# A change to a kernel

A Trainium2 kernel in raw Bass. Each change is traced through the code before it is run; then its result is given, and at the end why.

## The inputs

From the reference program:

~~~python
D_MODEL = 1024
BATCH = 1
SEQ = 512
DEPTH = 2
D_RNN = 1024
RNN_BLOCKS = 16
RNN_BLOCK = D_RNN // RNN_BLOCKS
CONV_WIDTH = 4
LRU_C = 8.0
N_HEADS = 16
QK_NOPE = 64
QK_ROPE = 32
V_HEAD = 64
Q_LORA = 384
KV_LORA = 256
ROPE_THETA = 10000.0
Q_BLOCK = 128
D_MIX = N_HEADS * V_HEAD
IN_WIDTH = 2 * D_RNN + Q_LORA + KV_LORA + QK_ROPE + 2 * D_MIX
D_FF = 3 * D_MODEL
FFN_CONV_WIDTH = 3
ALPHA = (2 * DEPTH) ** 0.25
BETA = (8 * DEPTH) ** -0.25
EPS = 1e-6
NEG_INF = -1e30
HY_WIDTH = D_MODEL // 4
HY_GROUPS = 4
ATT_WIDTH = D_MODEL // 2
ATT_HEADS = 4
ATT_HEAD_DIM = ATT_WIDTH // (2 * ATT_HEADS)
POOL_WINDOWS = (2, 4, 8, 16)
POOL_WIDTH = D_MODEL - HY_WIDTH - ATT_WIDTH
POOL_GROUP = POOL_WIDTH // len(POOL_WINDOWS)
IN_WIDTH_2 = 3 * HY_WIDTH + 3 * ATT_WIDTH + POOL_WIDTH
ROPE_THETA_2 = 500000.0
ROPE_DIM = ATT_HEAD_DIM // 4
HY_EMB = 33
HY_BANDS = (HY_EMB - 1) // 2
HY_FILTER_HIDDEN = 64
HY_DECAY_TARGET = 1e-2
HY_FAST_DECAY = 0.3
HY_SLOW_DECAY = 1.5
HY_SHIFT = 0.0
def setup_inputs(seed=0):
    out = dict(first_inputs(seed))
    for name, value in second_inputs(seed + 1).items():
        if name != "x":
            out[name + "_2"] = value
    return out
def setup_inputs(seed=0):
    import zlib
    import numpy as np
    out = dict(_drawn_inputs(seed))
    spreads = {}
    factors = {'gx_b': 8.0,
     'ga_b': 27.099,
     'q_norm_g': 8.0,
     'kv_norm_g': 8.0,
     'ffn_conv_b': 3.672,
     'hy_conv_b_2': 3.948,
     'hy_fb1_2': 6.194,
     'hy_freq1_2': 5.392,
     'hy_fb2_2': 4.656,
     'hy_freq2_2': 5.101,
     'att_lq1_2': 7.924,
     'att_lk1_2': 5.522,
     'att_lk2_2': 11.13,
     'att_subln_g_2': 3.466,
     'pool_b_2': 7.706,
     'pool_scale_2': 4.454,
     'moe_bgc_2': 7.952,
     'moe_bgf_2': 25.298,
     'ple_bg_2': 26.165,
     'att_lq2_2': 4.401}
    for name, (base, spread) in spreads.items():
        noise = np.random.default_rng([zlib.crc32(name.encode()), seed]).standard_normal(out[name].shape)
        drawn = base * np.exp(spread * noise) if base else spread * noise
        out[name] = jnp.asarray(drawn.astype(out[name].dtype))
    for name, factor in factors.items():
        out[name] = (out[name] * factor).astype(out[name].dtype)
    return out
~~~

## The kernel

This version passes the check below. Parts that the changes do not touch are left out, as marked.

~~~python
from contextlib import ExitStack
import numpy as np
import concourse.bass as bass
from concourse import mybir
F32 = mybir.dt.float32
F32R = mybir.dt.float32r
I32 = mybir.dt.int32
ALU = mybir.AluOpType
ACT = mybir.ActivationFunctionType
AXX = mybir.AxisListType.X
ds = bass.ds
P = 128
S = 512
D = 1024
# ... lines 15 to 59 left out
    at, out = 0, {}
# ... lines 61 to 67 left out
CST, NCST = columns([("ident", P), ("mask", P), ("invf", 1), ("sign", 1)])
class Count:
    def __init__(self, sem):
        self.sem, self.n, self.off = sem, 0, 0
# ... lines 72 to 92 left out
    def at(self, name, kb, shape, dt=F32):
        size = int(np.prod(shape[1:])) * 4
        off = self.base + int(kb * 1024)
        assert off + size <= self.end, (name, off + size - self.end)
        return self.nc.alloc_sbuf_tensor_at(name, shape, dt, offset=off)
class Shared:
    def __init__(self, nc, mem, ps):
        self.ps = ps
# ... lines 101 to 109 left out
        self.tk = mem.at("tk_1", 207.125, [P, 6, 4])
# ... lines 111 to 114 left out
def split_unit(g, nc, sem, sh, slot, split_slot, n, apart=None):
# ... lines 116 to 164 left out
def unit_products(pe, nc, sem, sh, xh, xl, bank, n, parity, first=True, last=True, ready=None, order=range(8), apart=None):
    pe.wait_ge(sem["w_split"], n + 1)
    wh, wl = apart or (sh.wh[:, parity, :, :], sh.wl[:, parity, :, :])
    for k in order:
        if ready is not None and k in ready:
            pe.wait_ge(sem[ready[k][0]], ready[k][1])
        mm = three(nc, bank, wh[:, k, :], wl[:, k, :], xh[:, k, :], xl[:, k, :],
                   first and k == order[0], last and k == order[-1])
    mm.then_inc(sem["unit_done"], 1)
def two_units(pe, nc, sem, sh, xh, xl, banks, n, parity, ready, order=tuple(range(C8)), at_first=1):
    pe.wait_ge(sem["w_split"], n + 2)
    for i, k in enumerate(order):
        pe.wait_ge(sem["x_ready"], ready + max(i + 1, at_first))
        for j in range(2):
            u = (parity + j) % 2
            mm = three(nc, banks[j], sh.wh[:, u, k, :], sh.wl[:, u, k, :], xh[:, k, :], xl[:, k, :],
                       i == 0, i == C8 - 1, skip_group_check=True)
# ... lines 182 to 184 left out
    def at(name, value):
        return value + layer * per_layer[name]
    return at
def shifted_norm(nc, sem, sh, r, z0, x0, t0, ident, ones_c, ones_d, eps, eps_copy, gain, shift, sqb, sqa, za, tk, of_x):
    ps, z, xh, xl = sh.ps, sh.z, sh.xh, sh.xl
# ... lines 190 to 192 left out
    delta, square, var, std, rstd, part = (tk[:, n, :] for n in range(6))
    class Tensor:
# ... lines 195 to 197 left out
        def sums(self, pe, filling=lambda step: None):
# ... lines 199 to 202 left out
            def every_channel(out, src):
                for j in range(4):
                    mm = nc.tensor.matmul(out[:, j * P:j * P + P], src[:, j:j + 1].to_broadcast([P, P]), ident, start=True, stop=True)
# ... lines 206 to 298 left out
                nc.scalar.activation(z[:, k, :], z[:, k, :], ACT.Identity, scale=gain(k), bias=shift(k)).then_inc(sem["xa_ready"], 1)
# ... lines 300 to 310 left out
                g.wait_ge(sem["xa_ready"], x0 + k + 1)
                nc.gpsimd.tensor_tensor(xl[:, k, :], z[:, k, :], xh[:, k, :], ALU.subtract).then_inc(sem["x_ready"], 1)
    return Tensor(), Vector(), Scalar(), Pool()
def entry_sums(nc, sem, sh, r, x0, ident, ones_d, bias, shift_b, eps, sqb, sqa, tk):
    ps, z = sh.ps, sh.z
    ps_bias, ps_sums, ps_sq, ps_sq7, ps_delta = ps[:, 7, 256:256 + C8], ps[:, 1, 0:4 * C8], ps[:, 3, 0:4], ps[:, 2, 0:4], ps[:, 4, :]
    delta, square, var, std, rstd, part = (tk[:, n, :] for n in range(6))
    class Tensor:
        def mean_bias(self, pe):
            nc.tensor.matmul(ps_bias, ones_d, bias, start=True, stop=True).then_inc(sem["bias_mm"], 1)
        def sums(self, pe):
# ... lines 322 to 326 left out
                pe.wait_ge(sem["xa_ready"], x0 + k + 1)
# ... lines 328 to 334 left out
            for j in range(4):
                nc.tensor.matmul(ps_delta[:, j * P:j * P + P], delta[:, j:j + 1].to_broadcast([P, P]), ident, start=True, stop=True)
# ... lines 337 to 357 left out
                act.wait_ge(sem["xa_ready"], x0 + k + 1)
# ... lines 359 to 365 left out
                                         ).then_inc(sem["xa_ready"], 1)
# ... lines 367 to 380 left out
def entry_norm(nc, sem, sh, ident, par, g0, b0, tk):
    ps, z, xh, xl = sh.ps, sh.z, sh.xh, sh.xl
    ps_delta, ps_rstd, rstd = ps[:, 4, :], ps[:, 5, :], tk[:, 4, :]
    def tensor(pe):
        for j in range(4):
            mm = nc.tensor.matmul(ps_rstd[:, j * P:j * P + P], rstd[:, j:j + 1].to_broadcast([P, P]), ident, start=True, stop=True)
        mm.then_inc(sem["in_rstd"], 1)
    def vector(dve, do):
        V = nc.vector
# ... lines 390 to 401 left out
            nc.scalar.activation(z[:, k, :], z[:, k, :], ACT.Identity, scale=g, bias=b).then_inc(sem["xa_ready"], 1)
    def pool(g):
        for k in range(C8):
            g.wait_ge(sem["xa_ready"], k + 1)
# ... lines 406 to 418 left out
def first_block(nc, mem, sh, d_x, d_pos, d_cst, d_w, d_gw, d_par, d_par2):
    with ExitStack() as ctx:
        ps, xh, xl = sh.ps, sh.xh, sh.xl
        at = mem.at
# ... lines 423 to 453 left out
        cst, ones_d, eps, par2, tk, apart_next = sh.cst, sh.ones_d, sh.eps, sh.par2, sh.tk, sh.apart
# ... lines 455 to 474 left out
        sem, sem_range = sems(nc, ctx, names)
# ... lines 476 to 479 left out
        def col(layer, name, k=0):
# ... lines 481 to 501 left out
        ident = cst[:, CST["ident"][0]:CST["ident"][0] + P]
        mask = cst[:, CST["mask"][0]:CST["mask"][0] + P]
        norms = [shifted_norm(nc, sem, sh, 2 * layer + n, (2 * layer + n) * C8, (2 * layer + n) * C8, layer * C8, ident, ones_c[:, :],
                              ones_d[:, :], eps[:, 3:4], eps[:, 2:3],
                              lambda k, layer=layer, n=n: col(layer, f"ln{n + 1}_g", k), lambda k, layer=layer, n=n: col(layer, f"ln{n + 1}_b", k),
                              sqb, sqa[:, :], za[:, :], tk, n == 1) for layer in range(DEPTH) for n in range(2)]
        ln2_b = PAR1["ln2_b"][0]
        entry = entry_sums(nc, sem, sh, 2 * DEPTH, (2 * DEPTH - 1) * C8, ident, ones_d[:, :], pars[DEPTH - 1][:, ln2_b:ln2_b + C8],
                           shift_b[:, :], eps[:, 0:1], sqb, sqa[:, :], tk)
        pos = at("pos", 196, [P, S], I32)
        with nc.Block() as block:
# ... lines 513 to 584 left out
            def _(pe):
                pe.sem_inc(sem["unit_done"], SPLIT)
                for layer in range(DEPTH):
# ... lines 588 to 675 left out
                    def turn(h):
# ... lines 677 to 681 left out
                        for bank, blocks in ((3, (0, 1)), (4, (3,)), (5, (2,))):
                            if bank == 5 and h >= 2 and h % 2 == 0:
                                pe.wait_ge(sem["y_taken"], at("y_taken", h // 2))
                            for b in blocks:
                                for j in range(b + 1):
                                    mm = nc.tensor.transpose(ps[:, bank, PT_AT[b] + j * P:PT_AT[b] + j * P + P],
                                                             pb[:, h % 2, PB_AT[b] + j * P:PB_AT[b] + j * P + P], ident)
# ... lines 689 to 696 left out
                    def turn_out(p):
                        pe.wait_ge(sem["o_ready"], at("o_ready", 2 * p + 2))
                        for b in range(4):
                            mm = nc.tensor.transpose(ps[:, 5, b * P:b * P + P], osb[:, b, :], ident)
# ... lines 701 to 803 left out
            def _(act):
# ... lines 805 to 813 left out
                for layer in range(DEPTH):
# ... lines 815 to 883 left out
                    def expo(h):
                        for i, b in enumerate(ORDER):
                            act.wait_ge(sem["nmax_ready"], at("nmax_ready", 4 * h + (i + 1 if i < 2 else 4)))
                            n, c = (b + 1) * P, h % 4 * 4 + b
                            nc.scalar.activation(pb[:, h % 2, PB_AT[b]:PB_AT[b] + n], ps[:, SCORE_BANK[b], SCORE_AT[b]:SCORE_AT[b] + n],
                                                 ACT.Exp, bias=small[:, 1, c:c + 1], accum_out=small[:, 2, c:c + 1]
# ... lines 890 to 1145 left out
                    def do(ins):
                        step.step(dve, ins)
# ... lines 1148 to 1216 left out
CST2, NCST2 = columns([("ident", P), ("perm", P), ("out_g", C8), ("out_b", C8)])
# ... lines 1218 to 1223 left out
PER2 = {"w_split": U2, "unit_done": U2, "z_ready": C8, "x_ready": 2 * C8, "xa_ready": 2 * C8, "par_in2": 16, "tab_in": 32,
# ... lines 1225 to 1236 left out
        "zt_mm": 4, "zt_taken": 4, "tk_mean": 4, "tk_sq": 4, "tk_std": 4, "tk_norm": 4, "xt_mm": 8, "pg_sig": C8, "pp_done": C8, "pt_hi": 4, "pt_lo": 4,
# ... lines 1238 to 1240 left out
        **{f"yg_in{c}": 32 for c in range(4)}}
def second_block(nc, mem, sh, sems_before, d_cst, d_tab, d_w, first_unit, d_par, d_p, d_pw, d_rt, d_eu, d_ed, xrows, ypicks, out):
    with ExitStack() as ctx:
        ps, z, xh, xl = sh.ps, sh.z, sh.xh, sh.xl
# ... lines 1245 to 1271 left out
        yg = at_("yg", 80, [P, 8, D])
# ... lines 1273 to 1285 left out
        apart, par, ones_d, eps, tk1 = sh.apart, sh.par2, sh.ones_d, sh.eps, sh.tk
# ... lines 1287 to 1290 left out
        earlier = at_("earlier", 154.75, [P, 5 * EXPERTS])
# ... lines 1292 to 1302 left out
        tk = at_("tk", 192, [P, 5, 4])
# ... lines 1304 to 1326 left out
        names = (STREAM_SEMS + LN_SEMS + SHIFT_SEMS + ["par_in2", "cst_in2", "tab_in", "trig_in", "p_in", "proj_evac2", "cos_done", "ot_taken", "hy_tap",
# ... lines 1328 to 1335 left out
                 "dn_half", "dn_mm", "y_lo", "y_hi", "y_out0", "y_out1", "yg_in0", "yg_in1", "yg_in2", "yg_in3", "zt_mm", "zt_taken",
                 "tk_mean", "tk_sq", "tk_std", "tk_norm", "xt_mm", "pg_sig", "pp_done", "pt_hi", "pt_lo", "pq_mm", "pq_evac", "stored", "in_rstd", "in_rows", "consts"])
        sem, sem_range = sems(nc, ctx, names)
# ... lines 1339 to 1346 left out
        ident = con("ident")
# ... lines 1348 to 1359 left out
        LAST_FIRST = (6, 7, 0, 1, 2, 3, 4, 5)
        entry = entry_norm(nc, sem, sh, sh.cst[:, 0:P], par, PAR2["in_g"][0], PAR2["in_b"][0], tk1)
        norms = [shifted_norm(nc, sem, sh, layer, (1 + layer) * C8, (1 + 2 * layer) * C8, layer * C8, ident, ones_c[:, :], ones_d[:, :],
# ... lines 1363 to 1365 left out
        with nc.Block() as block:
            @block.sync
            def _(sp):
                for layer in range(DEPTH):
# ... lines 1370 to 1418 left out
                    for c in range(4):
                        for q in range(2):
                            row = (4 * q + c) * P
                            sp.dma_start(yg[:, 2 * c + q, :], ypicks[row:row + P, :]).then_inc(sem[f"yg_in{c}"], 16)
                for i, k in enumerate(LAST_FIRST):
# ... lines 1424 to 1467 left out
                    g.wait_ge(sem["xrow_out"], at("xrow_out", 16 * 4))
                    def gather_rows(j):
                        if j >= 2:
                            g.wait_ge(sem["xgt_mm"], at("xgt_mm", j - 1))
                        nc.gpsimd.indirect_dma_start(xg[:, j % 2, :], None, xrows[:, :],
                                                     bass.IndirectOffsetOnAxis(ap=idx[:, j:j + 1], axis=0),
                                                     bounds_check=S - 1, oob_is_err=False).then_inc(sem[f"xg_in{j % 2}"], 16)
                    def spare_up(j):
                        k, last = j - EXPERTS, (layer + 1) * ROWS_E - 1
                        g.wait_ge(sem["up_mm"], at("up_mm", UP_PARTS * (j - EW_BUFS + 1)))
                        if k >= 2:
                            g.wait_ge(sem[f"es_up{k % 2}"], at(f"es_up{k % 2}", 16 * (k // 2)))
                        nc.gpsimd.indirect_dma_start(ew[:, j % EW_BUFS, 0:EW_UP], None, d_eu[:, :],
                                                     bass.IndirectOffsetOnAxis(ap=spare[:, k:k + 1], axis=0),
                                                     bounds_check=last, oob_is_err=False).then_inc(sem[f"es_up{k % 2}"], 16)
                    def spare_down(j):
                        k, last = j - EXPERTS, (layer + 1) * ROWS_E - 1
                        g.wait_ge(sem["dn_mm"], at("dn_mm", j - EW_BUFS + 1))
                        if k >= 2:
                            g.wait_ge(sem[f"es_dn{k % 2}"], at(f"es_dn{k % 2}", 16 * (k // 2)))
                        nc.gpsimd.indirect_dma_start(ew[:, j % EW_BUFS, EW_UP:], None, d_ed[:, :],
                                                     bass.IndirectOffsetOnAxis(ap=spare[:, k:k + 1], axis=0),
                                                     bounds_check=last, oob_is_err=False).then_inc(sem[f"es_dn{k % 2}"], 16)
                    def scatter_rows(j):
                        g.wait_ge(sem["y_lo"], at("y_lo", j + 1))
                        g.wait_ge(sem["y_hi"], at("y_hi", j + 1))
                        nc.gpsimd.indirect_dma_start(ypicks[:, :], bass.IndirectOffsetOnAxis(ap=dst[:, j:j + 1], axis=0),
                                                     (y_b if j % 2 else y_a)[:, :], None,
                                                     bounds_check=PICKS - 1, oob_is_err=False).then_inc(sem[f"y_out{j % 2}"], 16)
                    gather_rows(0)
                    gather_rows(1)
                    gather_rows(2)
                    for j in range(TILES):
                        if layer + 1 < DEPTH and j in NEXT_AT:
                            n = u0 + U2 + NEXT_AT.index(j)
                            split_units(g, nc, sem, sh, n, n + 1)
                        if EXPERTS <= j + EW_BUFS < TILES:
                            spare_up(j + EW_BUFS)
                        if j + 3 < TILES:
                            gather_rows(j + 3)
                        if EXPERTS <= j + EW_BUFS - 1 < TILES:
                            spare_down(j + EW_BUFS - 1)
                        if j:
                            scatter_rows(j - 1)
                    scatter_rows(TILES - 1)
                    if layer + 1 < DEPTH:
                        g.wait_ge(sem["dn_mm"], at("dn_mm", TILES))
                        split_apart(g, nc, sem, sh, u0 + U2 + SPLIT, apart)
                for n in range(2):
                    g.wait_ge(sem[f"xg_in{n}"], DEPTH * PER2[f"xg_in{n}"])
                    g.wait_ge(sem[f"y_out{n}"], DEPTH * PER2[f"y_out{n}"])
                    g.wait_ge(sem[f"es_up{n}"], DEPTH * PER2[f"es_up{n}"])
                    g.wait_ge(sem[f"es_dn{n}"], DEPTH * PER2[f"es_dn{n}"])
                nc.gpsimd.dma_reset(sem_range)
            @block.tensor
            def _(pe):
                pe.sem_inc(sem["unit_done"], SPLIT)
                for layer in range(DEPTH):
                    at = counts(layer, PER2)
                    T = nc.tensor
                    def unit(bank, n, parity, rh=xh, rl=xl, **kw):
                        unit_products(pe, nc, sem, sh, rh, rl, bank, at("w_split", n), parity, **kw)
                    def flat(w, n, half):
                        return w[:, n % 2, half * 4:half * 4 + 4, :].rearrange("p a b -> p (a b)")
# ... lines 1532 to 1538 stand in the diff
                            pe.wait_ge(sem["qk_ready"], at("qk_ready", n - 1))
                        T.matmul(ps[:, 4 + n % 2, :], con("perm"), qk[:, n, :], start=True, stop=True
                                 ).then_inc(sem["rot_mm"], 1)
                    def filters(t):
                        if t >= 2:
                            pe.wait_ge(sem["kf_win"], at("kf_win", t - 1))
                        T.matmul(ps[:, 6 + t % 2, :], hid[0:FH, 1, t * P:t * P + P], col("fw3", 0, 2 * HW, FH),
                                 start=True, stop=True).then_inc(sem["filt_mm"], 1)
                    for n in range(2 * AC):
                        if n >= 4:
                            pe.wait_ge(sem["cos_done"], at("cos_done", n - 3))
                        unit(ps[:, n % 4, :], V_QK + n, n % 2, apart=apart if n == 0 else None)
                        if n == 0:
                            pe.wait_ge(sem["par_in2"], at("par_in2", 16))
                            pe.wait_ge(sem["tab_in"], at("tab_in", 32))
                            pe.wait_ge(sem["pool_in"], at("pool_in", PC))
                            T.matmul(ps[0:FH, 6, :], col("fw1", 0, FH, FEMB), emb[0:FEMB, :],
                                     start=True, stop=True).then_inc(sem["f_mm"], 1)
                            pe.wait_ge(sem["lam_prod"], at("lam_prod", 1))
                            pe.wait_ge(sem["consts"], 2)
                            pe.wait_ge(sem["cst_in2"], 16)
                            T.matmul(ps[:, 7, 0:2], ones[:, :], lamt[:, 0:2], start=True, stop=True).then_inc(sem["lam_mm"], 1)
                        else:
                            rotate(n - 1)
                        if n == 3:
                            pe.wait_ge(sem["sine"], at("sine", 1))
                            pe.wait_ge(sem["lam_exp"], at("lam_exp", 1))
                            T.matmul(ps[0:FH, 7, :], col("fw2", 0, FH, FH), hid[0:FH, 0, :], start=True, stop=True
                                     ).then_inc(sem["f_mm"], 1)
                        if n == 2 * AC - 2:
                            pe.wait_ge(sem["sine"], at("sine", 2))
                        if n >= 2 * AC - 2:
                            filters(n - (2 * AC - 2))
                    rotate(2 * AC - 1)
                    pe.wait_ge(sem["cos_done"], at("cos_done", 2 * AC))
                    for q in range(AC):
                        n = V_V + q
                        if q in (1, 2):
                            filters(q + 1)
                        pe.wait_ge(sem["w_split"], at("w_split", n + 1))
                        for kk in range(2):
                            k = 2 * q + kk
                            for t in range(4):
                                tok = slice(t * P, t * P + P)
                                mm = three(nc, ps[:, t, :], xh[:, k, tok], xl[:, k, tok], flat(sh.wh, n, kk), flat(sh.wl, n, kk),
                                           k == 0, k == 7, skip_group_check=True)
                        mm.then_inc(sem["unit_done"], 1)
                    def hyena_unit(j):
                        if j == 0:
                            pe.wait_ge(sem["kf_win"], at("kf_win", 4))
                        if j == 1:
                            pe.wait_ge(sem["norm_raw"], at("norm_raw", 1))
                        if j in (2, 3):
                            pe.wait_ge(sem["hy_ready"], at("hy_ready", j - 1))
                        if j >= HY_EARLY:
                            pe.wait_ge(sem["spec_evac"], at("spec_evac", 2 * NF - 5 + j))
                        unit(ps[:, 6 + j % 2, :], hy_unit(j), hy_unit(j) % 2)
                    def values_out():
                        pe.wait_ge(sem["hy_v"], at("hy_v", HYC))
                        for c in range(HYC):
                            for t in range(4):
                                mm = T.transpose(ps[:, 6 + c, t * P:t * P + P], hy[:, 4 + c, t * P:t * P + P], ident)
                            mm.then_inc(sem["vt_mm"], 1)
                    def spectra(n):
                        u = V_DFT + n // 2
# ... lines 1604 to 1616 left out
                    def inverse(q):
# ... lines 1618 to 1622 left out
                        for kk in range(2):
                            f = 2 * q + kk
                            for c in range(HYC):
                                ch = slice(c * P, c * P + P)
                                mm = three(nc, ps[:, 6 + c, :], ys_h[:, f, ch], ys_l[:, f, ch], flat(sh.wh, n, kk),
                                           flat(sh.wl, n, kk), f == 0, f == 7, skip_group_check=True)
                        mm.then_inc(sem["unit_done"], 1)
                    def scores(n):
# ... lines 1631 to 1635 left out
                        for c in range(2):
                            q, k = stacks[h][c], stacks[h][2 + c]
                            T.matmul(ps[:, 2 * (n % 2) + c, :], q[:, b * P:b * P + P], k[:, :], start=True, stop=False)
                        for c in range(2):
                            q, own, kl = stacks[h][c], slice(64 * c, 64 * c + 64), stacks[h][4]
                            mm = T.matmul(ps[:, 2 * (n % 2) + c, :], q[own, b * P:b * P + P], kl[own, :], start=False, stop=True)
                        mm.then_inc(sem["s_mm2"], 1)
                    def turn(n):
# ... lines 1644 to 1650 left out
                        for j in range(4):
                            mm = T.transpose(ps[:, 4, j * P:j * P + P], pexp[:, n % 2, 0, j * P:j * P + P], ident)
                        mm.then_inc(sem["t_mm2"], 1)
                    def weigh(n):
# ... lines 1655 to 1658 left out
                        for j in range(4):
                            mm = T.matmul(ps[:, 5, 0:P], att[:, n % 2, j * P:j * P + P], v4[:, j, h * P:h * P + P],
                                          start=(j == 0), stop=(j == 3))
                        mm.then_inc(sem["o_mm2"], 1)
                    def turn_out(h):
                        pe.wait_ge(sem["o_nrm"], at("o_nrm", h + 1))
                        pe.wait_ge(sem["at_ready"], at("at_ready", 4 * AHEADS if h == AHEADS - 1 else 4 * h + 7))
                        for b in range(4):
                            mm = T.transpose(ps[:, 4, b * P:b * P + P], osb[:, h % 2, b, :], ident)
# ... lines 1668 to 1673 left out
                    for c in range(HYC):
                        for t in range(4):
                            for w in range(2):
                                mm = T.matmul(ps[:, 7, c:c + 1], filt[:, t, w, c * P:c * P + P], ones[:, 0:1],
                                              start=(t + w == 0), stop=(t == 3 and w == 1), skip_group_check=True)
                    mm.then_inc(sem["norm_mm"], 1)
                    for n in range(PC):
                        pe.wait_ge(sem["pool_y"], at("pool_y", n + 1))
                        T.matmul(ps[:, 4 + n, :], col("poolw", n * P, P), pacc[:, n, 0:S], start=True, stop=True
# ... lines 1683 to 1708 left out
                    for m in range(C8):
                        if m >= 4:
                            pe.wait_ge(sem["z_ready"], at("z_ready", C8 + m - 3))
                        unit(ps[:, (m + 2) % 4, :], V_OUT + m, m % 2, mix_h, mix_l,
                             ready=last_ones if m == 0 else None, order=mix_order)
# ... lines 1714 to 1733 left out
                    def rows_out(n):
# ... lines 1735 to 1737 left out
                        for k in range(4):
                            mm = T.transpose(ps[:, 4 + half, k * P:k * P + P], z[:, half * 4 + k, t * P:t * P + P], ident)
                        mm.then_inc(sem["xrow_mm"], 1)
                    pe.wait_ge(sem["xa_ready"], at("xa_ready", 2 * C8))
# ... lines 1742 to 1744 left out
                    for t in range(4):
                        mm = T.transpose(ps[:, 7, t * 20:t * 20 + 20], logits[:, t * P:t * P + P], ident[0:20, 0:20])
                    mm.then_inc(sem["route_mm"], 1)
                    def rank_picks():
                        pe.wait_ge(sem["picks"], at("picks", 1))
                        pe.wait_ge(sem["rt_in"], at("rt_in", 16))
                        T.matmul(ps[:, 7, P:P + 4 * EXPERTS], rt[:, 0:P], rsc[:, 2, :], start=True, stop=False)
                        T.matmul(ps[:, 7, P:P + 4 * EXPERTS], ones[:, :], earlier[:, 0:4 * EXPERTS], start=False, stop=True)
                        T.matmul(ps[:, 7, 256:256 + EXPERTS], ones[:, :], earlier[:, 4 * EXPERTS:5 * EXPERTS], start=True, stop=True
                                 ).then_inc(sem["rank_mm"], 1)
                    def list_slots():
                        pe.wait_ge(sem["slots"], at("slots", 1))
                        for i in range(8):
                            mm = T.matmul(ps[:, 6, 0:2 * TILES], one_r[:, i, :], slot_rhs[:, i, :, :].rearrange("p a b -> p (a b)"),
# ... lines 1759 to 1770 left out
                    def turn_rows(j):
                        pe.wait_ge(sem[f"xg_in{j % 2}"], at(f"xg_in{j % 2}", 16 * (j // 2 + 1)))
                        if j == 1:
                            pe.wait_ge(sem["pp_done"], at("pp_done", C8))
                        if j:
                            pe.wait_ge(sem["xgt_lo"], at("xgt_lo", 2 * j))
                        for k in range(C8):
                            mm = T.transpose(ps[:, turn_bank(j) + k // 4, k % 4 * P:k % 4 * P + P], xg[:, j % 2, k * P:k * P + P], ident)
                        mm.then_inc(sem["xgt_mm"], 1)
                    pe.wait_ge(sem["pt_lo"], at("pt_lo", 4))
                    pe.wait_ge(sem["pg_sig"], at("pg_sig", C8))
                    for m in range(PLE_EARLY, C8):
                        for k in range(2):
                            n = 2 * (m - PLE_EARLY) + k
                            mm = three(nc, ps[:, m % 4, :], late_wh[:, n, :], late_wl[:, n, :], pT_h[:, k, :], pT_l[:, k, :], k == 0, k == 1)
                        mm.then_inc(sem["pq_mm"], 1)
                        if m == C8 - 2:
                            turn_rows(0)
                    pe.wait_ge(sem["pp_done"], at("pp_done", C8 - 1))
                    def expert_up(j):
                        b = j % EW_BUFS
                        if j >= 2:
                            pe.wait_ge(sem["hact"], at("hact", j - 1))
                        for u in range(UP_PARTS):
                            n = UP_PARTS * j + u
                            if u % 2 == 0:
                                pe.wait_ge(sem["xgt_lo"], at("xgt_lo", 2 * j + u // 2 + 1))
                            pe.wait_ge(sem["e_lo"], at("e_lo", n + 1))
                            for i in range(2):
                                k, part = 2 * u + i, slice(i * S, i * S + S)
                                mm = three(nc, ps[:, 2 + j % 2, :], xgT_h[:, k, :], xgT_l[:, k, :], ew_h[:, n % HI_SLOTS, part],
                                           ew_l[:, b, k * S:k * S + S], k == 0, k == C8 - 1)
                            mm.then_inc(sem["up_mm"], 1)
                    def turn_hidden(j):
                        pe.wait_ge(sem["hact"], at("hact", j + 1))
                        for f in range(EC):
                            mm = T.transpose(ps[:, 4, f * P:f * P + P], hact[:, f * P:f * P + P], ident)
                        mm.then_inc(sem["hactt_mm"], 1)
                    def expert_down(j):
                        b = j % EW_BUFS
                        pe.wait_ge(sem["hactt"], at("hactt", j + 1))
                        if j < EXPERTS:
                            pe.wait_ge(sem[f"ew_dn{b}"], at(f"ew_dn{b}", 16 * (j // EW_BUFS + 1)))
                        else:
                            k = j - EXPERTS
                            pe.wait_ge(sem[f"es_dn{k % 2}"], at(f"es_dn{k % 2}", 16 * (k // 2 + 1)))
                        if j:
                            pe.wait_ge(sem["y_lo"], at("y_lo", j))
                            pe.wait_ge(sem["y_hi"], at("y_hi", j))
                        for half in range(2):
                            for f in range(EC):
                                a_ = EW_UP + f * D + half * S
                                mm = T.matmul(ps[:, 5 + half, :], hactT[:, f, :], ew[:, b, a_:a_ + S], start=(f == 0), stop=(f == EC - 1))
                            mm.then_inc(sem["dn_mm" if half else "dn_half"], 1)
                    for j in range(TILES):
                        expert_up(j)
                        if j:
                            turn_hidden(j - 1)
                        if j + 1 < TILES:
                            turn_rows(j + 1)
                        if j:
                            expert_down(j - 1)
                    turn_hidden(TILES - 1)
                    expert_down(TILES - 1)
                    for c in range(4):
                        if c == 2:
                            pe.wait_ge(sem["y_lo"], at("y_lo", TILES))
# ... lines 1838 to 1844 stand in the diff
                        pe.wait_ge(sem["tk_norm"], at("tk_norm", c + 1))
                        for i, k in enumerate(LAST_FIRST):
                            mm = T.transpose(ps[:, k, c * P:c * P + P], yg[:, 2 * c, k * P:k * P + P], ident)
                            if i % 4 == 3:
                                mm.then_inc(sem["xt_mm"], 1)
            @block.scalar
            def _(act):
                for layer in range(DEPTH):
                    at = counts(layer, PER2)
                    A = nc.scalar.activation
                    if layer == 0:
                        entry[2](act)
                    act.wait_ge(sem["x_ready"], at("x_ready", C8))
                    a, w = TAB["trig"]
                    act.dma_start(trig[:, :, :], d_tab[:, a:a + w].rearrange("p (a n) -> p a n", a=2)).then_inc(sem["trig_in"], 16)
                    a, w = TAB["win"]
                    act.dma_start(win[:, :, :], d_tab[:, a:a + w].rearrange("p (a n) -> p a n", a=4)).then_inc(sem["trig_in"], 16)
                    def hy_tile(j):
                        u = HY_ORDER[j]
                        act.wait_ge(sem["unit_done"], at("unit_done", SPLIT + hy_unit(j) + 1))
                        A(hy[:, u, :], ps[:, 6 + j % 2, :], ACT.Identity, scale=col("hw", 3 * HYC + u), bias=col("hb", u)
                          ).then_inc(sem["hy_tap"], 1)
                    def filter_sin(n):
                        act.wait_ge(sem["angle"], at("angle", n + 1))
                        A(hid[0:FH, n, :], hid[0:FH, n, :], ACT.Sin).then_inc(sem["sine"], 1)
                    act.wait_ge(sem["pool_zero"], at("pool_zero", 1))
                    for n in range(PC):
                        act.wait_ge(sem["unit_done"], at("unit_done", SPLIT + V_POOL + n + 1))
                        A(pool[:, n, PADW:PADW + S], ps[:, 6 + n, :], ACT.Copy).then_inc(sem["pool_in"], 1)
                    for n in range(2 * AC):
                        act.wait_ge(sem["unit_done"], at("unit_done", SPLIT + V_QK + n + 1))
                        A(qk[:, n, :], ps[:, n % 4, :], ACT.Copy, scale=0.125 if n < AC else 1.0).then_inc(sem["proj_evac2"], 1)
                        if n == 1:
                            act.wait_ge(sem["lam_mm"], at("lam_mm", 1))
                            A(lamt[:, 2:4], ps[:, 7, 0:2], ACT.Exp).then_inc(sem["lam_exp"], 1)
                        if n == 2:
                            filter_sin(0)
                        if n == 5:
                            filter_sin(1)
                    def stack_high(h):
                        qa, qb, ka, kb, _ = stacks[h]
                        act.wait_ge(sem["qk_ready"], at("qk_ready", AC + h + 1))
                        if h == 2:
                            act.wait_ge(sem["st_lo"], at("st_lo", 2))
                        if h == 3:
                            act.wait_ge(sem["st_lo"], at("st_lo", 3))
                            act.wait_ge(sem["s_mm2"], at("s_mm2", 4))
                        A(qa[0:64, :], qk[0:64, h, :], ACT.Copy)
                        A(qb[64:P, :], qk[64:P, h, :], ACT.Copy)
                        A(ka[0:64, :], qk[0:64, AC + h, :], ACT.Copy)
                        A(ka[64:P, :], qk[0:64, AC + h, :], ACT.Copy)
                        A(kb[0:64, :], qk[64:P, AC + h, :], ACT.Copy)
                        A(kb[64:P, :], qk[64:P, AC + h, :], ACT.Copy).then_inc(sem["st_hi"], 1)
                    stack_high(0)
                    stack_high(1)
                    stack_high(2)
                    act.wait_ge(sem["unit_done"], at("unit_done", SPLIT + V_V + AC))
                    for t in range(4):
                        A(v4[:, t, :], ps[:, t, :], ACT.Copy).then_inc(sem["v_ready2"], 1)
                    act.wait_ge(sem["kf_done"], at("kf_done", 2))
                    A(filt[:, :, :, :], filt[:, :, :, :], ACT.Square).then_inc(sem["sqk"], 1)
                    def spectra_out(n):
                        if n % 2:
                            act.wait_ge(sem["unit_done"], at("unit_done", SPLIT + V_DFT + n // 2 + 1))
# ... lines 1909 to 1915 left out
                    def expo(n):
# ... lines 1917 to 1919 left out
                        for c in range(2):
                            A(pexp[:, n % 2, c, :], ps[:, 2 * (n % 2) + c, :], ACT.Exp,
                              bias=small[:, n % 2, 2 + c:3 + c], accum_out=small[:, n % 2, 4 + c:5 + c]
# ... lines 1923 to 1928 left out
                    def head_out(n):
# ... lines 1930 to 1935 left out
                        A(hid[:, 0, 0:P], ps[:, 5, 0:P], ACT.Square, scale=r, accum_out=headv[:, h % 2, b:b + 1]
# ... lines 1937 to 2052 left out
                    for c in range(4):
                        act.wait_ge(sem["tk_mean"], at("tk_mean", c + 1))
                        A(yg[:, 2 * c + 1, :], yg[:, 2 * c, :], ACT.Square, bias=tk[:, 1, c:c + 1], accum_out=tk[:, 2, c:c + 1]
                          ).then_inc(sem["tk_sq"], 1)
                        act.wait_ge(sem["tk_sq"], at("tk_sq", c + 1))
                        A(tk[:, 3, c:c + 1], tk[:, 2, c:c + 1], ACT.Sqrt, scale=1.0 / D, bias=eps[:, 0:1]).then_inc(sem["tk_std"], 1)
                    if layer + 1 < DEPTH:
                        act.wait_ge(sem["par_in2"], at("par_in2", 32))
                    for i, k in enumerate(LAST_FIRST):
# ... lines 2062 to 2069 left out
                            A(z[:, k, :], ps[:, k, :], ACT.Identity, scale=g_, bias=b_).then_inc(sem["xa_ready"], 1)
            @block.vector
            def _(dve):
                step = Count(sem["dve_step2"])
                dve.sem_inc(sem["z_ready"], C8)
                for layer in range(DEPTH):
                    at = counts(layer, PER2)
                    V = nc.vector
                    def do(ins):
                        step.step(dve, ins)
# ... lines 2080 to 2375 left out
                        else:
                            do(ins)
                    OV = TILES - EXPERTS
                    whose = rsc[:, 9:11, :].rearrange("p a b -> p (a b)")[:, 0:OV * E].rearrange("p (j e) -> p j e", e=E)
                    owner = rsc[:, 8, 32:32 + OV]
                    do(V.tensor_tensor(whose, upto.unsqueeze(1).to_broadcast([P, OV, E]),
                                       con_rt("spare").unsqueeze(2).to_broadcast([P, OV, E]), ALU.is_le))
                    do(V.reduce_sum(owner.unsqueeze(2), whose, AXX))
                    do(V.scalar_tensor_tensor(owner, owner, float(P), con_rt("tok", 1).to_broadcast([P, OV]), ALU.mult, ALU.add))
                    V.tensor_scalar(spare[:, :], owner, float(NOWHERE + layer * ROWS_E), None, ALU.add).then_inc(sem["spare_ready"], 1)
                    gated_early(2)
                    gated_early(3)
                    def weights_low(j, parts):
                        b = j % EW_BUFS
                        for u in parts:
                            n = UP_PARTS * j + u
                            dve.wait_ge(sem["e_hi"], at("e_hi", n + 1))
                            V.tensor_tensor(ew_l[:, b, u * D:u * D + D], ew[:, b, u * D:u * D + D], ew_h[:, n % HI_SLOTS, :], ALU.subtract
                                            ).then_inc(sem["e_lo"], 1)
                    dve.wait_ge(sem["slot_mm"], at("slot_mm", 1))
                    place = ps[:, 6, 0:TILES]
                    do(V.tensor_scalar(wrap[:, :], place, float(S - NOWHERE), -float(S), ALU.is_ge, ALU.mult))
                    do(V.tensor_scalar(dst[:, :], place, float(NOWHERE), None, ALU.add))
                    do(V.tensor_copy(slot_gate[:, :], ps[:, 6, TILES:2 * TILES]))
                    V.scalar_tensor_tensor(idx[:, :], wrap[:, :], float(NOWHERE), place, ALU.add, ALU.add).then_inc(sem["idx_ready"], 1)
                    for m in range(PLE_EARLY, C8):
                        dve.wait_ge(sem["pq_mm"], at("pq_mm", m + 1))
                        V.scalar_tensor_tensor(spec[:, m, :], spec[:, m, :], 1.0, ps[:, m % 4, :], ALU.add, ALU.mult
                                               ).then_inc(sem["pp_done"], 1)
                        if m < C8 - 1:
                            weights_low(0, (m - PLE_EARLY,))
                    def turn_evac(j):
                        for half in range(2):
                            dve.wait_ge(sem["xgt_hi"], at("xgt_hi", 2 * j + half + 1))
                            V.tensor_tensor(xgT_l[:, 4 * half:4 * half + 4, :], ps[:, turn_bank(j) + half, :].rearrange("p (k t) -> p k t", t=P),
                                            xgT_h[:, 4 * half:4 * half + 4, :], ALU.subtract).then_inc(sem["xgt_lo"], 1)
                    def hidden_evac(j):
                        dve.wait_ge(sem["hactt_mm"], at("hactt_mm", j + 1))
                        V.tensor_copy(hactT[:, :, :], ps[:, 4, 0:EC * P].rearrange("p (f t) -> p f t", t=P)).then_inc(sem["hactt"], 1)
                    def y_evac(j):
                        dve.wait_ge(sem["dn_mm"], at("dn_mm", j + 1))
                        if j >= 2:
                            dve.wait_ge(sem[f"y_out{j % 2}"], at(f"y_out{j % 2}", 16 * (j // 2)))
                        V.tensor_copy((y_b if j % 2 else y_a)[:, S:2 * S], ps[:, 6, :]).then_inc(sem["y_hi"], 1)
                    dve.wait_ge(sem["xrow_mm"], at("xrow_mm", 8))
                    dve.wait_ge(sem["pp_done"], at("pp_done", C8))
                    turn_evac(0)
                    weights_low(0, (UP_PARTS - 1,))
                    for j in range(TILES):
                        if j + 1 < TILES:
                            weights_low(j + 1, range(UP_PARTS - 1))
                        if j < C8:
                            do(V.scalar_tensor_tensor(z[:, j, :], z[:, j, :], ALPHA, spec[:, j, :], ALU.mult, ALU.add))
                        if j:
                            hidden_evac(j - 1)
                        if j + 1 < TILES:
                            turn_evac(j + 1)
                        dve.wait_ge(sem["silu"], at("silu", j + 1))
                        if j:
                            dve.wait_ge(sem["hactt_mm"], at("hactt_mm", j))
                        V.scalar_tensor_tensor(hact[:, :], sil[:, :], slot_gate[:, j:j + 1], ps[:, 2 + j % 2, DE:2 * DE],
                                               ALU.mult, ALU.mult).then_inc(sem["hact"], 1)
                        if j:
                            y_evac(j - 1)
                        if j + 1 < TILES:
# ... lines 2441 to 2455 stand in the diff
                        do(V.reciprocal(tk[:, 4, c:c + 1], tk[:, 3, c:c + 1]))
# ... lines 2457 to 2463 stand in the diff
                    row_norm(3)
                    for i, k in enumerate(LAST_FIRST):
                        if layer + 1 < DEPTH:
                            dve.wait_ge(sem["xa_ready"], at("xa_ready", 2 * C8 + i + 1))
                            V.tensor_tensor(xl[:, k, :], z[:, k, :], xh[:, k, :], ALU.subtract).then_inc(sem["x_ready"], 1)
                        elif i % 2:
                            if i % 4 == 1:
                                dve.wait_ge(sem["xt_mm"], at("xt_mm", 7 + i // 4))
                            V.tensor_scalar(z[:, k, :], ps[:, k, :], con("out_g", k, 1), con("out_b", k, 1), ALU.mult, ALU.add
                                            ).then_inc(sem["x_ready"], 1)
def build(nc, d, out):
    with ExitStack() as ctx:
        ps = ctx.enter_context(nc.psum_tensor("ps", [P, 8, S], F32))
        mem = Memory(nc)
        sh = Shared(nc, mem, ps)
        sem_range = first_block(nc, mem, sh, d["x"], d["pos"], d["cst"], d["w"], d["gw"], d["par1"], d["par2"])
        xrows = nc.dram_tensor("xrows", (S, D), F32, kind="Internal").ap()
        ypicks = nc.dram_tensor("ypicks", (PICKS, D), F32, kind="Internal").ap()
        second_block(nc, mem, sh, sem_range, d["cst2"], d["tab"], d["w"], DEPTH * U1, d["par2"], d["p"], d["pw"], d["rt"], d["eu"], d["ed"], xrows, ypicks, out)
def _blocks(w):
    k, m = w.shape
    return w.reshape(k // P, P, m // P, P).transpose(2, 1, 0, 3)
def _units(w):
    b = _blocks(w)
    m, p, k, n = b.shape
    return b.reshape(m, p, k // 8, 8 * n).transpose(0, 2, 1, 3).reshape(m * (k // 8), p, 8 * n)
def _cols(v):
    return np.asarray(v).reshape(-1, P).T
def _swap(w):
    h = w.shape[-1] // 2
    return np.concatenate([w[..., h:], w[..., :h]], -1)
def _first_layout(a):
    out = {}
    w1, gw, par = [], [], []
    for l in range(DEPTH):
        w_in = a["w_in"][l]
        q0 = 2 * D
        kv0 = q0 + QC * P
        r0 = kv0 + KVC * P
        ga0 = r0 + ROPE
        gb0 = ga0 + D
        wr = w_in[:, r0:ga0]
        tile = np.concatenate([np.zeros((D, 64), np.float32), wr, _swap(wr)], 1)
        order = [w_in[:, kv0:r0], tile, w_in[:, q0:kv0], w_in[:, 0:D]]
        gate_a, gate_b = _units(w_in[:, ga0:gb0]), _units(w_in[:, gb0:])
        w1.append(_units(np.concatenate(order, 1)))
        uq = a["w_uq"][l].reshape(QC, P, HEADS, NOPE + ROPE)
        uq = np.concatenate([uq, _swap(uq[..., NOPE:])], -1)
        ukv = a["w_ukv"][l].reshape(KVC, P, HEADS, NOPE + VH)
        val = ukv[..., NOPE:].reshape(KVC, P, 2, S)
        w1.append(val.transpose(2, 1, 0, 3).reshape(2, P, KVC * S))
        g_rnn, qk = _units(w_in[:, D:2 * D]), []
        for p in range(PAIRS):
            bl = [uq[c, :, 2 * p + h] for h in range(2) for c in range(QC)]
            bl += [ukv[c, :, 2 * p:2 * p + 2, :NOPE].reshape(P, P) for c in range(KVC)]
            qk.append(np.concatenate(bl, 1)[None])
            tile = np.zeros((P, 2, P), np.float32)
            for n, g in enumerate(("gx_w", "ga_w")):
                tile[:64, n, :64], tile[64:, n, 64:] = a[g][l][2 * p], a[g][l][2 * p + 1]
            gw.append(tile.reshape(P, 2 * P))
        w1 += [g_rnn[:EARLY], qk[0], g_rnn[EARLY:]]
        for p in range(PAIRS):
            w1 += qk[p + 1:p + 2] + [gate_b[p:p + 1], gate_a[p:p + 1]]
        w1.append(_units(a["w_out"][l]))
        up = _units(a["w_up"][l]).reshape(2, FC, P, 1024).transpose(1, 0, 2, 3).reshape(2 * FC, P, 1024)
# ... lines 2529 to 2535 left out
    out["x"] = np.asarray(a["x"])[0].T.reshape(C8, P, S).transpose(1, 0, 2)
# ... lines 2537 to 2540 left out
    half = ROPE // 2
# ... lines 2542 to 2551 left out
def _tables():
# ... lines 2553 to 2558 left out
    idft = _wide_units(np.concatenate([np.cos(ang).T, np.sin(ang).T], 0) / S)
    cst = {}
    cst["ident"] = np.eye(P)
# ... lines 2562 to 2577 left out
    cst["z"] = _rows(np.concatenate([tt[:, None], np.cos(za), -np.sin(za)], 1).T)
# ... lines 2579 to 2653 left out
def kernel(**inputs):
# ... lines 2655 to 2664 left out
    return np.ascontiguousarray(y.transpose(1, 0, 2).reshape(D, S).T).reshape(1, S, D)
~~~

## The check

Each version is built for the chip and then run in the instruction-level simulator with its race detector on. The run must end, and the outputs must be finite and agree with the reference within bounds. A version can fail by a data race, a semaphore race, a deadlock, NaN or inf, wrong values, a read of memory that it has not written, or a refusal by the build. The simulator fills memory that was never written with NaN and refuses most reads of bytes that still belong to an earlier tile.

## Change 1, to the kernel above

~~~diff
--- before.py
+++ after.py
@@ -1532,7 +1532,7 @@
                     if layer == 0:
                         entry[0](pe)
                     two_units(pe, nc, sem, sh, xh, xl, (ps[:, 6, :], ps[:, 7, :]), at("w_split", V_POOL), 0, at("x_ready", 0),
-                              **({"order": LAST_FIRST, "at_first": 2} if layer else {}))
+                              **({"order": LAST_FIRST} if layer else {}))
                     def rotate(n):
                         pe.wait_ge(sem["proj_evac2"], at("proj_evac2", n + 1))
                         if n >= 2:
@@ -1838,7 +1838,12 @@
                         if c == 3:
                             pe.wait_ge(sem["y_hi"], at("y_hi", TILES))
                         for k in range(C8):
-                            mm = T.transpose(ps[:, 2 * c + k // 4, k % 4 * P:k % 4 * P + P], z[:, k, c * P:c * P + P], ident)
+                            T.transpose(ps[:, 2 * c + k // 4, k % 4 * P:k % 4 * P + P], z[:, k, c * P:c * P + P], ident)
+                    for c in range(4):
+                        pe.wait_ge(sem[f"yg_in{c}"], at(f"yg_in{c}", 32))
+                        for half in range(2):
+                            mm = T.matmul(ps[:, 2 * c + half, :], ident, yg[:, 2 * c + 1, half * S:half * S + S], start=False, stop=True,
+                                          skip_group_check=True)
                         mm.then_inc(sem["zt_mm"], 1)
                     pe.wait_ge(sem["zt_taken"], at("zt_taken", 4))
                     for c in range(4):
@@ -2441,15 +2446,11 @@
                             weights_low(j + 1, (UP_PARTS - 1,))
                     hidden_evac(TILES - 1)
                     y_evac(TILES - 1)
-                    def pick_rows(c):
+                    def row_sum(c):
                         dve.wait_ge(sem["zt_mm"], at("zt_mm", c + 1))
-                        dve.wait_ge(sem[f"yg_in{c}"], at(f"yg_in{c}", 32))
-                        V.tensor_tensor(yg[:, 2 * c, :], yg[:, 2 * c, :], ps[:, 2 * c:2 * c + 2, :].rearrange("p a b -> p (a b)"), ALU.add
-                                        ).then_inc(sem["zt_taken"], 1)
-                    def row_sum(c):
+                        V.scalar_tensor_tensor(yg[:, 2 * c, :], yg[:, 2 * c, :], 1.0, ps[:, 2 * c:2 * c + 2, :].rearrange("p a b -> p (a b)"),
+                                               ALU.mult, ALU.add, accum_out=tk[:, 0, c:c + 1]).then_inc(sem["zt_taken"], 1)
                         dve.wait_ge(sem["zt_taken"], at("zt_taken", c + 1))
-                        do(V.scalar_tensor_tensor(yg[:, 2 * c, :], yg[:, 2 * c + 1, :], 1.0, yg[:, 2 * c, :], ALU.mult, ALU.add,
-                                                  accum_out=tk[:, 0, c:c + 1]))
                         V.tensor_scalar(tk[:, 1, c:c + 1], tk[:, 0, c:c + 1], -1.0 / D, None, ALU.mult).then_inc(sem["tk_mean"], 1)
                     def row_norm(c):
                         dve.wait_ge(sem["tk_std"], at("tk_std", c + 1))
@@ -2457,7 +2458,6 @@
                         V.tensor_scalar(yg[:, 2 * c, :], yg[:, 2 * c, :], tk[:, 1, c:c + 1], tk[:, 4, c:c + 1], ALU.add, ALU.mult
                                         ).then_inc(sem["tk_norm"], 1)
                     for c in range(4):
-                        pick_rows(c)
                         row_sum(c)
                         if c:
                             row_norm(c - 1)
~~~

### Trace

1. The diff, hunk by hunk.
 - Hunk 1: the layer-1 call of `two_units` loses `"at_first": 2`. It keeps order `LAST_FIRST = (6, 7, 0, 1, 2, 3, 4, 5)`, so `at_first` becomes the default 1. It touches banks 6 and 7 and semaphore `x_ready`.
 - Hunk 2: the 32 transposes of `z` into banks 0-7 lose their `zt_mm` increments. A second loop over c waits for `yg_in{c}` at 32, then does two `ident` matmuls of `yg[:, 2c+1]` with `start=False` into banks 2c and 2c+1, and increments `zt_mm`.
 - Hunk 3: `pick_rows` disappears. `row_sum` adds `yg[:, 2c]` and the two banks, with the sum into `tk[:, 0, c]`, incrementing `zt_taken`. A `do(...)` goes away.
 - Hunk 4: the call of `pick_rows(c)` goes.

2. Hunk 1, the counts. `at("x_ready", 0)` in layer 1 is 0 + 1·`2 * C8` = 16. In layer 0 the entry accounts for 8 and the norm for 8, so the tail raises 17 to 24, one per i in `LAST_FIRST`, through `V.tensor_tensor(xl[:, k, :], z[:, k, :], xh[:, k, :], ALU.subtract).then_inc(sem["x_ready"], 1)`. `two_units` waits for `ready + max(i + 1, at_first)`. Before, the first trip waited for 18 and the second for 18. Now the first trip waits for 17, the second for 18, the last for 24.

3. What does 17 prove? It proves that DVE finished `xl` for k = 6, after `dve.wait_ge(sem["xa_ready"], at("xa_ready", 2 * C8 + i + 1))` with i = 0, which is 17. So ACT has finished `A(z[:, k, :], ps[:, k, :], ACT.Identity, scale=g_, bias=b_).then_inc(sem["xa_ready"], 1)` for k = 6, its read of bank 6. The operand `x` for k = 6 is thus complete, and the wait suffices for the inputs.

4. Does it suffice for the outputs? The banks passed are `(ps[:, 6, :], ps[:, 7, :])`. At i = 0, k = 6, the loop `for j in range(2)` writes `banks[0]` = bank 6 and then `banks[1]` = bank 7, with `i == 0` as the start flag. Bank 7 at that time holds the transposed rows of channel chunk 7, written by `T.transpose(ps[:, k, c * P:c * P + P], yg[:, 2 * c, k * P:k * P + P], ident)`. ACT reads them for k = 7 at i = 1, after its increment to 17. Semaphore value 17 says nothing about that read; 18 does, because it follows `xa_ready` 18. The removed `at_first` of 2 was the term that held the first matmul until both banks were drained.

5. Is there another wait between them? On PE, from the last transposes of layer 0 to the layer-1 call, the printed code has only `two_units`' `pe.wait_ge(sem["w_split"], n + 2)`. That counts weight units split by the Pool engine and carries no knowledge of ACT's read of bank 7. `entry[0](pe)` runs only in layer 0. The `unit` helper is called later. Some of ACT's tail lines are left out, but the printed increment line reads bank k in the same instruction that signals k, and DVE waits one count per i. The read at k = 7 therefore stands after the signal for k = 6 on ACT's queue, and no printed wait makes PE follow it.

6. Consequence on the machine: PE may start `three(...)` into bank 7 when DVE finishes the k = 6 subtract, while ACT is reading bank 7 or has not yet read it. The Trainium skill's PSUM page says that two engines on one bank and quadrant at once are a collision, raised as an error and not arbitrated, with wrong data for the reader. If the write lands before the read, chunk 7 is replaced by partial products. Either way the two accesses are unordered.

7. Hunk 2, who writes what. The transposes for all four c come first, then the adding matmuls; c = 0 uses banks 0, 1, c = 3 uses banks 6, 7. The guards `if c == 2: y_lo` and `if c == 3: y_hi` remain in the first loop, ahead of the transposes of banks 4 to 7. `zt_mm` still rises four times per layer, matching `"zt_mm": 4`; at c = 0 its increment follows every transpose. DVE reading banks 0, 1 while PE works on 2, 3 touches distinct banks.

8. Written bits: do the adding matmuls add? A transpose into column block 3 of a bank comes after blocks 0 to 2. If `transpose` carries the first-matmul flag, each one clears the bits of the whole 2 KiB bank, by the PSUM page of the Trainium skill. Then only the last 128 columns have their bit set, and `start=False` overwrites columns 0 to 383 with `yg[:, 2c+1]` and adds in columns 384 to 511. The z share would be lost from three quarters of the values. If the transpose carries no flag, the old bits decide. The flag is not printed, so this stays a strong suspicion of finite wrong values rather than a settled fault.

9. Operands of the adding matmul: `ident` is [128, 128] F32, the moving slice `yg[:, 2c+1, half*512:...]` is 512 columns, and the output is one bank of 512 fp32. All legal for TensorE.

10. Hunk 3, the lost wait. `pick_rows` carried `dve.wait_ge(sem[f"yg_in{c}"], at(f"yg_in{c}", 32))` for both DMAs. PE now waits for that same 32, the full count of two DMAs of 16, before the matmuls whose completion raises `zt_mm`, which DVE waits for. The read of `yg[:, 2c]` is ordered through PE.

11. The new `scalar_tensor_tensor` has one SBUF tensor and one PSUM tensor, [128, 1024] each, writes over its first input elementwise, and the accumulator goes to `tk[:, 0, c]`. One PSUM input is within the VectorE rule. The following `zt_taken` wait at c + 1 covers the read of `tk[:, 0, c]`. ACT's write over `yg[:, 2c+1]` follows `tk_mean`, which follows `zt_mm`, so PE has read it by then. PE's final transposes wait for `zt_taken` 4, after the four DVE reads of all eight banks.

12. The removed `do(...)` takes one step from `Count`; the remaining `do` calls count from the same object, and `zt_taken` now does that ordering.

13. Weighing: hunk 3 closes. Hunk 2 may spoil values through the written bits, but that would show only in the comparison at the end. Hunk 1 leaves PE's write of bank 7 at layer 1 unordered with ACT's read of bank 7 for k = 7, on every build, and the race detector meets it during the run. The forecast is a data race on PSUM bank 7 at the start of the second layer.

Verdict before the run: it fails with a data race (chance of passing: 4 in 100).

### Result

The version failed with a data race.

~~~text
PsumBankConflict: PSUM bank conflict (core 0): PE WRITE(ps) and the earlier Activation READ(ps) both use PSUM bank 7, partitions 0-31, and nothing orders them: the earlier instruction is Activation instruction #1192 and engine PE is only synchronized with Activation instructions through #1190.
Prior Instruction I-20116 : ACT Activation out=[dt.float32@z_54_set+3584:[[4096, 128], [1, 512]]] in=[dt.float32@ps_set+3584:[[4096, 128], [1, 512]], dt.float32@par2_55_set+56:[[1157, 128], [1, 1]], dt.float32@par2_55_set+48:[[1157, 128], [1, 1]], 0] func=ActivationFunctionType.Identity  update:S[xa_ready]++1
Current Instruction I-16335 :  PE Matmult out=[dt.float32@ps_set+3584:[[4096, 128], [1, 512]]] in=[dt.float32r@xh_49_set+3072:[[4096, 128], [1, 512]], dt.float32r@wh_52_set+1792:[[2048, 128], [1, 128]]] start_tensor_calc=True stop_tensor_calc=False tile_size=(128, 128) tile_position=(0, 0) 
~~~

## Trying a fix

Step 4 found it: instruction #1192 is the Activation read of bank 7, while PE knows Activation only through #1190. Count 18 must precede the first pair, so the lost `at_first` returns. Step 8's separate bit hazard is closed too: one start per bank, then accumulation.

~~~diff
--- before.py
+++ after.py
@@ -1533,5 +1533,5 @@
                         entry[0](pe)
                     two_units(pe, nc, sem, sh, xh, xl, (ps[:, 6, :], ps[:, 7, :]), at("w_split", V_POOL), 0, at("x_ready", 0),
-                              **({"order": LAST_FIRST} if layer else {}))
+                              **({"order": LAST_FIRST, "at_first": 2} if layer else {}))
                     def rotate(n):
                         pe.wait_ge(sem["proj_evac2"], at("proj_evac2", n + 1))
@@ -1839,5 +1839,6 @@
                             pe.wait_ge(sem["y_hi"], at("y_hi", TILES))
                         for k in range(C8):
-                            T.transpose(ps[:, 2 * c + k // 4, k % 4 * P:k % 4 * P + P], z[:, k, c * P:c * P + P], ident)
+                            T.matmul(ps[:, 2 * c + k // 4, k % 4 * P:k % 4 * P + P], z[:, k, c * P:c * P + P], ident,
+                                     start=(k % 4 == 0), stop=False, skip_group_check=True)
                     for c in range(4):
                         pe.wait_ge(sem[f"yg_in{c}"], at(f"yg_in{c}", 32))
~~~

The wait for 18 orders both bank reads before PE's first pair. In each bank one start clears the bits, the four z blocks overwrite and set them, and the `yg` product adds everywhere. No semaphore count or space changes. The remaining risks are rounding in the identity products, a hidden race in the second layer's tail, and a fault in left-out lines; a pass is more likely. Chance of passing: 80 in 100.

The patched version passed the check.

The pass bears out the restored wait, which cures the race. It takes back the first hunk: bank 6's first product, which needs only 17, again waits with bank 7's for 18. The other hunks stay, with the first loop's transposes now matmuls. No run tested that second edit alone, so step 8's hazard is neither shown nor refuted, and the patched version was not run on a chip.

## Why change 1 failed

The deciding rule, as the message applies it: two engines' accesses to one bank and quadrant must be ordered; the Trainium skill's PSUM page states the chip's rule behind it, that two engines must not access one bank and quadrant together. By that page a chip could be harmed too, because nothing arbitrates: an overlap raises an error and the read mostly returns wrong data. Before the change, `"at_first": 2` protected these lines.

The trace in hindsight. The forecast of the trace was right. Steps 3 to 5 decided it, and they hold. Step 5 noted that some of ACT's tail lines are left out; the message shows the same instruction reading bank 7 and incrementing `xa_ready`.

Step 8 left open whether `T.transpose` clears the bank's written bits each time. The race came first, and the patched version replaced those transposes, so no run settles that. The patched version does not have that hazard: with `start=(k % 4 == 0)` only the first block in each bank clears the bits, and all 512 columns are set when the `start=False` product of `yg` adds.

To carry over. When a change lowers the count a matmul waits for, check that the count, or another wait ahead of the write, covers every PSUM bank the first trip writes as well as the operands it reads. Here one operand's readiness released writes into two banks.
